# A change to a kernel

A Trainium2 kernel in raw Bass. Each change is traced through the code before it is run; then its result is given, and at the end why.

## The inputs

From the reference program:

~~~python
D_MODEL = 1024
BATCH = 1
SEQ = 128
DEPTH = 2
DEC_BATCH = 1
DEC_SEQ = 512
PAST_LEN = 128
GRID_W = 64
N_MIXERS = 2
N_ATTN_LAYERS = (DEPTH + N_MIXERS - 1) // N_MIXERS
N_POOL_LAYERS = DEPTH // N_MIXERS
N_HEADS = 8
N_KV_HEADS = 2
HEAD_DIM = 128
GROUP = N_HEADS // N_KV_HEADS
QKV_DIM = (N_HEADS + 2 * N_KV_HEADS) * HEAD_DIM
ROPE_AXIS_DIM = HEAD_DIM // 2
ROPE_THETA = 10000.0
Q_BLOCK = 128
POOL_WINDOWS = (2, 4, 8, 16)
N_POOL_GROUPS = 4
POOL_GROUP_DIM = D_MODEL // N_POOL_GROUPS
PEER_HEADS = 8
PEER_N_KEYS = 128
PEER_N_EXPERTS = PEER_N_KEYS * PEER_N_KEYS
PEER_TOPK = 16
PEER_QUERY_DIM = 256
PEER_HALF = PEER_QUERY_DIM // 2
PEER_BLOCK = 128
EPS = 1e-6
kernel_name = "hybrid_dit_gqa_pool_peer_step"
_drawn_inputs = setup_inputs
def setup_inputs(seed: int = 0) -> dict:
    key = jax.random.key(seed)
    ks = jax.random.split(key, 24)
    f32 = jnp.float32
    nrm = lambda k, shp: jax.random.normal(k, shp, f32)
    return {
        "x_prompt": nrm(ks[0], (BATCH, SEQ, D_MODEL)),
        "x_sample": nrm(ks[1], (DEC_BATCH, DEC_SEQ, D_MODEL)),
        "cache_k": nrm(ks[2], (DEC_BATCH, N_ATTN_LAYERS, PAST_LEN, N_KV_HEADS, HEAD_DIM)),
        "cache_v": nrm(ks[3], (DEC_BATCH, N_ATTN_LAYERS, PAST_LEN, N_KV_HEADS, HEAD_DIM)),
        "c": nrm(ks[4], (DEC_BATCH, D_MODEL)),
        "c_ctx": nrm(ks[5], (D_MODEL,)),
        "ada_w": nrm(ks[6], (DEPTH, D_MODEL, 6 * D_MODEL)) * (0.5 * D_MODEL ** -0.5),
        "ada_b": nrm(ks[7], (DEPTH, 6 * D_MODEL)) * 0.02,
        "norm_mix_g": 1.0 + 0.1 * nrm(ks[8], (DEPTH, D_MODEL)),
        "norm_ffn_g": 1.0 + 0.1 * nrm(ks[9], (DEPTH, D_MODEL)),
        "final_norm_g": 1.0 + 0.1 * nrm(ks[10], (D_MODEL,)),
        "attn_w_qkv": nrm(ks[11], (N_ATTN_LAYERS, D_MODEL, QKV_DIM)) * D_MODEL ** -0.5,
        "attn_q_norm_g": 1.0 + 0.1 * nrm(ks[12], (N_ATTN_LAYERS, HEAD_DIM)),
        "attn_k_norm_g": 1.0 + 0.1 * nrm(ks[13], (N_ATTN_LAYERS, HEAD_DIM)),
        "attn_w_o": nrm(ks[14], (N_ATTN_LAYERS, N_HEADS * HEAD_DIM, D_MODEL)) * (N_HEADS * HEAD_DIM) ** -0.5,
        "pool_w": nrm(ks[15], (N_POOL_LAYERS, N_POOL_GROUPS, POOL_GROUP_DIM, POOL_GROUP_DIM)) * POOL_GROUP_DIM ** -0.5,
        "pool_scale": 1.0 + 0.1 * nrm(ks[16], (N_POOL_LAYERS, D_MODEL)),
        "peer_wq": nrm(ks[17], (DEPTH, D_MODEL, PEER_HEADS * PEER_QUERY_DIM)) * D_MODEL ** -0.5,
        "peer_keys": nrm(ks[18], (DEPTH, PEER_HEADS, 2, PEER_N_KEYS, PEER_HALF)) * PEER_HALF ** -0.5,
        "peer_u": nrm(ks[19], (DEPTH, PEER_N_EXPERTS, D_MODEL)) * D_MODEL ** -0.5,
        "peer_v": nrm(ks[20], (DEPTH, PEER_N_EXPERTS, D_MODEL)),
    }
def setup_inputs(seed=0):
    import zlib
    import numpy as np
    out = dict(_drawn_inputs(seed))
    spreads = {}
    factors = {'attn_q_norm_g': 2.679}
    for name, (base, spread) in spreads.items():
        noise = np.random.default_rng([zlib.crc32(name.encode()), seed]).standard_normal(out[name].shape)
        drawn = base * np.exp(spread * noise) if base else spread * noise
        out[name] = __import__('jax').numpy.asarray(drawn.astype(out[name].dtype))
    for name, factor in factors.items():
        out[name] = (out[name] * factor).astype(out[name].dtype)
    return out
~~~

## The kernel

This version passes the check below. Parts that the changes do not touch are left out, as marked.

~~~python
from contextlib import ExitStack
import numpy as np
import concourse.bass as bass
from concourse import mybir
ALU = mybir.AluOpType
ACT = mybir.ActivationFunctionType
AX = mybir.AxisListType
F32 = mybir.dt.float32
U32 = mybir.dt.uint32
P = 128
D = 1024
K = D // P
DEPTH = 2
TS, TP = 512, 128
T = TS + TP
TILES = T // P
SEGS = ((0, TS), (TS, T))
NH, NKV, HD = 8, 2, 128
KT = (P + TS) // P
SCALE = HD ** -0.5
EPS = 1e-6
WINDOWS = (2, 4, 8, 16)
PH, NKEY, TOPK = 8, 128, 16
HP = 2 * PH
BLOCKS = ((0, 1, 16), (1, 2, 8), (3, 4, 4), (7, 9, 2))
CANDS = sum(n * w for _, n, w in BLOCKS)
NCAND = CANDS - 1
NE = NKEY * NKEY
CH = 512
NADA = 6 * D // CH
NMIX = 2 * D // CH
PAD = 8
PW = PAD + TS + 2 * PAD + TP + PAD
PSEG = ((PAD, PAD + TS), (3 * PAD + TS, 3 * PAD + T))
LOWEST = -3.0e38
GT = 2
DT = TILES - GT
TD = DT * P
NG = GT * P
RING = 8
GROUP = 8
GROUPS = NKEY // GROUP
ITERS = GROUPS // 2
ROWS = NG // ITERS
PER = ROWS // GROUP
PAIRS = NKEY // 2
XCUT = 4
XK = K // XCUT
TB = 64
HOT = 4
SLOTS = 4
HALF = PH // 2
TH = T // 2
QG = NH // 2
UNITS = 2 * TILES
CHUNKS = 4 * TILES
SCR = 3
F32R = mybir.dt.float32r
O_C = 0
O_B = O_C + 2 * K
O_G = O_B + DEPTH * 6 * K
O_H = O_G + 5 * K
O_PS = O_H + 2
N_SMALL = O_PS + K
C_ID, C_ONE, C_ROT, C_IO, C_SEL = 0, P, 2 * P, 3 * P, 4 * P
C_TH = C_SEL + 2
C_RT = C_TH + TOPK
N_RT = sum(w - 1 for w in WINDOWS)
N_CONST = C_RT + N_RT
CG = 4
CW = P // CG
ADA_FIRST = [(0, j) for j in range(NMIX)]
ADA_MID = [(0, j) for j in range(NMIX, 5 * D // CH)]
ADA_LATER = ([(0, j) for j in range(5 * D // CH, NADA)] + [(1, j) for j in range(3 * D // CH)],
             [(1, j) for j in range(5 * D // CH, NADA)])
EARLY = [("ada",) + a for a in ADA_FIRST[2:]]
ADA_POOL = [(1, j) for j in range(3 * D // CH, 5 * D // CH)]
def order_of_units():
    def norm(i):
        return [(("norm", i), "A"), (("ntok", i), "A"), (("nrow", i), "A")]
    def ada(some, i):
        return ([(("ada",) + some[i], "A")] if i < len(some) else []) + ([(("adat",) + some[i - 1], "A")] if i else [])
    first = lambda kind, j: ((kind,) + ADA_FIRST[j], "M")
    o = [first("ada", 0), first("ada", 1), first("adat", 0), (("norm", 0), "A"), first("ada", 2), (("ntok", 0), "A"),
# ... lines 85 to 118 left out
def chunk_at(t, p):
    return p if t % 2 == 0 else 3 - p
def place_of(t, j):
    return chunk_at(t, j)
def half_at(t, p):
    return p if t % 2 == 0 else 1 - p
def route_order(L):
    late = [("ada",) + a for a in ADA_LATER[L]]
    done = []
    def next_ada():
        unit = late[len(done)]
        done.append(unit)
        return [unit] + ([("adat",) + done[-2][1:]] if len(done) > 1 else [])
    def queries(t, some):
        return [("wq", L, t, chunk_at(t, p)) for p in some]
    o = queries(0, range(4)) + queries(1, range(4))
# ... lines 135 to 147 left out
def build(nc, ins, outs):
    xT_d, small_d, const_d, trig_d, ck_d, cv_d, ada_d, qkv_d, wo_d, pw_d, wq_d, keys_d, u_d, v_d, uT_d, vP_d = ins
    y_d, nk_d, nv_d = outs
    ORDER = order_of_units()
    A, Dn, Tn, Mn, Nn = {}, {}, {}, {}, {}
    BEFORE, R, R_END = {}, {}, {}
# ... lines 154 to 167 left out
    STORES, LAST_LOAD, SHARED = {}, {}, {}
# ... lines 169 to 188 left out
    CN = {c[0]: n for n, c in enumerate(chunks)}
    for unit, first_use in SHARED.items():
        CN[unit] = CN[first_use]
    with ExitStack() as ctx:
        def sb(name, shape, dt=F32, where=None):
            return (where or ctx).enter_context(nc.sbuf_tensor(name, shape, dt))
        def sem(name):
            return ctx.enter_context(nc.semaphore(name))
        bankA = [ctx.enter_context(nc.psum_tensor(f"bankA{i}", [P, 1024], F32)) for i in range(2)]
        bankD = [ctx.enter_context(nc.psum_tensor(f"bankD{i}", [P, 1024], F32)) for i in range(2)]
        gates_d = nc.dram_tensor("gates_scratch", [TD // TB, P, NKEY, TB], F32).ap()
# ... lines 200 to 218 left out
        ident = const[:, C_ID:C_ID + P]
# ... lines 220 to 224 left out
        with ExitStack() as front:
# ... lines 226 to 236 left out
                prob = sb("prob", [P, 2, KT * P], where=att)
# ... lines 238 to 249 left out
            QT, OT = qT[:, 0:NH, :], qT[:, NH:2 * NH, :]
# ... lines 251 to 253 left out
            def split_pair(flat, b):
                pair = flat[:, b * 2 * D:(b + 1) * 2 * D]
                return pair[:, 0:D], pair[:, D:2 * D]
# ... lines 257 to 334 left out
        t_free = sem("t_free")
# ... lines 336 to 352 left out
        pth_ready = sem("pth_ready")
# ... lines 354 to 414 left out
        NSPLIT = NH + NKV + 2
        QFIRST = NKV + 2
        def split_chunk(u):
            if u < QFIRST:
                return CN[("qkv", 2)]
            if u < NSPLIT:
                return CN[("qkv", (u - QFIRST) // 4)]
            return CN[("wo", (u - NSPLIT) // 4)]
        def split_source(u):
            w = wch[:, split_chunk(u) % 2, :].rearrange("p (k n) -> p k n", n=CH)
            if NKV <= u < QFIRST:
                k0 = (u - NKV) * (K // 2)
                return w[:, k0:k0 + K // 2, NKV * HD:CH]
            return w[:, :, u % 4 * P:(u % 4 + 1) * P]
        def split_parts(u):
            some = vw_split if NKV <= u < QFIRST else pw_split if u < NSPLIT else ow_split
            n = NKV * HD if NKV <= u < QFIRST else P
            return [part.rearrange("p (k n) -> p k n", n=n) for part in some[u % 2]]
        def turned_head(n):
            return bankD[0][:, n % 2 * 512:n % 2 * 512 + TS]
        def of_unit(table, n):
            h, t = divmod(n, TILES)
            i = t * QG + h % QG
            return table[:, h // QG, i:i + 1]
        def split_of(head):
            return head - NH if head >= NH else QFIRST + head
        @block.sync
        def _(sp):
            def source(name):
                if name[0] == "ada":
                    return ada_d[name[1], name[2]]
                if name[0] == "qkv":
                    return qkv_d[name[1]]
                if name[0] == "wo":
                    return wo_d[name[1]]
                if name[0] == "wq":
                    return wq_d[name[1], name[3]]
                return pw_d
            def store_gates(L, t):
                for half in range(2):
                    n = (L * DT + t) * 2 + half
                    sp.wait_ge(g_out, (n + 1) * (TB // HOT) + 2)
                    sp.dma_start(gates_d[2 * t + half], gbuf[:, half, :, :]).then_inc(stored[half], 16)
            def load_u(L, p, slot):
                sp.dma_start(uraw[:, slot, :], uT_d[L, bass.ds(p, 1)].rearrange("o p n -> (o p) n")
                             ).then_inc(uraw_ready[slot], 16)
            def load_v(L, p, slot):
                sp.dma_start(vraw[:, slot, :], vP_d[L, bass.ds(p, 1)].rearrange("o p n -> (o p) n")
                             ).then_inc(vraw_ready[slot], 16)
            def load_gates(e, slot):
                sp.dma_start(wflat[:, slot * ngp:(slot + 1) * ngp].rearrange("p (b n) -> p b n", n=4 * TB),
                             gates_d[:, :, bass.ds(e, 4), :].rearrange("b p i t -> p b (i t)")
                             ).then_inc(gp_ready[slot], 16)
            def expert_loads(L):
                def group(g, last=False):
                    for p in range(GROUP // 2):
                        q = g * GROUP + (2 * p + L * NKEY)
                        if not (last and p >= 2):
                            sp.wait_ge(ul_ready, q + (2 + 2))
                            load_u(L, g * (GROUP // 2) + (p + 2), p % 2)
                            sp.wait_ge(vl_ready, q + (2 + 2))
                            load_v(L, g * (GROUP // 2) + (p + 2), p % 2)
                        if p % 2 and not last:
                            sp.wait_ge(wm_ready, q + (2 + 4))
                            load_gates(g * GROUP + (2 * p + 6), p // 2)
# ... lines 480 to 494 left out
            for n, (name, last) in enumerate(chunks):
# ... lines 496 to 528 left out
                if n in LAST_LOAD:
                    L = LAST_LOAD[n]
# ... lines 531 to 539 left out
        def _(pool):
            pool.sem_inc(hotg_ready, 1)
            for u in range(QFIRST):
                pool.wait_ge(whi_ready, u + 1)
                hi, lo = split_parts(u)
                pool.tensor_tensor(lo, split_source(u), hi.bitcast(F32), ALU.subtract).then_inc(wlo_first, 1)
            for L in range(DEPTH):
                if L == 1:
# ... lines 548 to 573 left out
                def scale_hot(t):
                    pool.wait_ge(pickT_ready, t + 1 + L * DT)
                    with pool.Fori(0, P // HOT // SLOTS) as k:
                        for b in range(SLOTS):
                            pool.wait_ge(hot_ready, (t + L * DT) * (P // HOT) + k * SLOTS + (b + 1))
                            pool.sem_inc(pool_passed, 1)
                            t0 = k * SLOTS * HOT + b * HOT
                            pool.tensor_tensor(
                                hot[:, b, 0, :, :], hot[:, b, 0, :, :],
                                pickT[:, 2, bass.ds(t0, HOT)].unsqueeze(2).to_broadcast([P, HOT, P]),
                                ALU.mult).then_inc(hotg_ready, 1)
                def gather(table, slot, g):
                    pool.indirect_dma_start(
                        out=row_buf[slot], out_offset=None, in_=table.rearrange("l e d -> (l e) d"),
                        in_offset=bass.IndirectOffsetOnAxis(ap=idxc[:, g % 2, slot:slot + 1], axis=0),
                    ).then_inc(row_ready[slot], 16)
                def gather_ring(table, i, it, g):
                    pool.wait_ge(rows_free, it * ROWS + (g * RING + 1))
                    rows_of = bass.ds(i * ROWS + g * RING, RING) if not isinstance(i, int) else slice(
                        i * ROWS + g * RING, i * ROWS + (g + 1) * RING)
                    pool.tensor_copy(idxc[:, g % 2, :], idx[:, rows_of]).then_inc(idx_copied, 1)
                    pool.wait_ge(idx_copied, it * (ROWS // RING) + (g + 1))
                    pool.sem_inc(pool_passed, 1)
                    for j in range(RING):
                        pool.wait_ge(rows_free, it * ROWS + (g * RING + j + 1))
                        pool.sem_inc(pool_passed, 1)
                        gather(table, j, g)
# ... lines 601 to 618 left out
        def _(act):
# ... lines 620 to 623 left out
            def turn_and_score(u):
                L = u // CHUNKS
                act.wait_ge(qT_full, u + 1)
                act.copy(qTt[:, :], turned[L]).then_inc(qT_copied, 1)
                if u >= SCR:
                    act.wait_ge(sc_used, u - SCR + 1)
                act.wait_ge(sc_full, u + 1)
                act.copy(sc[:, u % SCR, :, :], scored[L].rearrange("p (c n) -> p c n", n=NKEY)).then_inc(sc_copied, 1)
            def exponent(L, t):
                act.wait_ge(gexp_in, L * TILES + t + 1)
                act.activation(gt[:, t % 2, :], gt[:, t % 2, :], ACT.Exp).then_inc(gexp_out, 1)
            def keep_gates(L, t):
                for half in range(2):
                    n0 = ((L * DT + t) * 2 + half) * (TB // HOT)
                    act.wait_ge(stored[half], 16 * (L * DT + t + 1))
                    with act.Fori(0, TB // HOT // 2) as k:
                        for b in range(2):
                            act.wait_ge(g_full, k * 2 + (n0 + b + 1 + SLOTS))
                            act.copy(gbuf[:, half, :, bass.ds(k * 2 * HOT + b * HOT, HOT)],
                                     bankD[1][:, b * 512:(b + 1) * 512].rearrange("p (t i) -> p i t", i=NKEY)
                                     ).then_inc(g_out, 1)
            def route(L):
                waiting = None
                for name in route_order(L):
                    kind = name[0]
                    if kind == "wq":
# ... lines 650 to 654 left out
                        act.wait_ge(r_full, n + 1)
                        act.copy(qtok[:, :], ring[L][n % 2]).then_inc(r_free, 1)
                        waiting = (L * TILES + name[2]) * 4 + place_of(name[2], name[3])
                        continue
                    if kind == "picks":
                        continue
                    if kind == "ada":
                        n = R[name]
                        act.wait_ge(r_full, n + 1)
                        act.copy(adar[:, name[2] % 2, :], ring[L][n % 2]).then_inc(r_free, 1)
                    elif kind == "adat":
                        n = R[name]
                        act.wait_ge(r_full, n + 1)
                        j = name[2]
                        act.copy(mod[:, name[1], j // 2, 4 * (j % 2):4 * (j % 2) + 4, :],
                                 ring[L][n % 2][:, 0:8].rearrange("p (m c) -> p m c", c=2)).then_inc(r_free, 1)
                    if waiting is not None:
# ... lines 672 to 676 left out
                    elif kind == "htok":
                        act.wait_ge(stored[1], 16 * ((L + 1) * DT + 1))
                        act.copy(hh[:, :, :], hT[:, :, 0:TD]).then_inc(split_h, 1)
                        for j in range(GT):
                            act.wait_ge(htok_full, L * GT + j + 1)
                            act.copy(htok[:, j, :], htok_bank[L][j][:, :]).then_inc(htok_ready, 1)
                exponent(L, TILES - 1)
            def experts(L):
                def split_u(q, b, c, n):
                    act.wait_ge(a_done, q + 1)
                    act.sem_inc(act_passed, 1)
                    act.wait_ge(uraw_ready[b], n * 16 + 16)
                    act.copy(uh[:, c, :], uraw[:, b, c * D:(c + 1) * D]).then_inc(uh_ready, 1)
                def group(g, last=False):
                    for c in range(GROUP):
# ... lines 692 to 700 left out
                        act.wait_ge(vraw_ready[b], n * 16 + 16)
                        act.copy(vh[:, c % 2, :], vraw[:, b, c % 2 * D:(c % 2 + 1) * D]).then_inc(vh_ready, 1)
                        act.wait_ge(wm_ready, q + 5)
                        act.copy(wh[:, c % 2, :], wt[:, c % 2, :]).then_inc(wh_ready, 1)
                        if not (last and c >= GROUP - 2):
                            split_u(q + 2, 1 - b, c % 2, n + b)
# ... lines 707 to 717 left out
                act.wait_ge(v_done, (L + 1) * NKEY + 2)
                act.copy(ytok[:, 0, :], ybank[0][:, :]).then_inc(yt_act, 1)
                act.copy(ytok[:, 2, :], ybank[2][:, :]).then_inc(yt_act, 1)
            def split_weight(u):
                n = split_chunk(u)
                act.wait_ge(chunk_ready[n % 2], 16 * (n // 2 + 1))
                act.copy(split_parts(u)[0], split_source(u)).then_inc(whi_ready, 1)
            def shift(i):
                L, half = divmod(i, 2)
                for k in range(K):
                    act.wait_ge(scaled, i * K + k + 1)
                    dst = [hhi[:, k, a:b] for a, b in SEGS] if i == 0 else [pads[:, k, q0:q1] if i == 2 else hT[:, k, a:b] for (a, b), (q0, q1) in zip(SEGS, PSEG)]
                    for c, (a, b) in enumerate(SEGS):
                        last = act.activation(dst[c], hT[:, k, a:b], ACT.Identity,
                                              bias=mod[:, L, 3 * half, k, c:c + 1])
                    last.then_inc(h_ready, 1)
                if i:
                    act.sem_inc(a_free, 1)
            act.sem_inc(gelu_ready, 2)
            act.sem_inc(g_out, 2)
            for name, cls in ORDER:
                kind = name[0]
                if kind == "experts":
                    route(name[1])
                    experts(name[1])
                if kind == "wo" and name[1] < K - 2:
                    act.wait_ge(d_full, Dn[name] + 1)
                    split_weight(NSPLIT + name[1] + 2)
                if cls == "T" and name[1] % TILES < TILES - 1:
                    h, t = divmod(name[1], TILES)
                    if t == 0 and h >= 2:
                        act.wait_ge(m_full, Mn[("pv", h - 2)] + 1)
                    act.wait_ge(t_full, Tn[name] + 1)
                    act.copy(PTh[:, h % 2, :, t * P:(t + 1) * P],
                             bankD[0][:, 0:KT * P].rearrange("p (j q) -> p j q", q=P)).then_inc(pth_ready, 1)
                if cls not in ("A", "M"):
                    continue
                n = (Mn if cls == "M" else A)[name]
                bank = bankD[1] if cls == "M" else bankA[n % 2]
                if kind == "norm":
                    i = name[1]
                    if i == 0:
                        act.wait_ge(step, 1)
                    act.activation(actg[:, 0:1], epsb[:, 0:1], ACT.Sqrt)
                    for k in range(K):
                        if i == 0:
                            act.wait_ge(x_ready[k // XK], 16)
                        if i in (1, 3):
                            act.wait_ge(d_free, Dn[("wo", k) if i == 1 else ("pool", k | 1)] + 1)
                        elif i:
                            act.wait_ge(d_free, Dn[("ob", i // 2 - 1, k)] + 1)
                        act.activation(sq[:, k, :], xT[:, k, :], ACT.Square).then_inc(sq_ready, 1)
                    act.wait_ge(a_full, n + 1)
                    act.copy(std[:, :], bank[:, 0:T]).then_inc(a_free, 1)
                    continue
                if kind == "nrow":
                    if name[1] < 4:
                        shift(name[1])
                    continue
                if kind == "score":
                    act.wait_ge(negmax_ready, name[1] + 1)
                    if name[1] >= 2:
                        act.wait_ge(t_full, Tn[("pt", name[1] - 2)] + 1)
                act.wait_ge(m_full if cls == "M" else a_full, n + 1)
                free = m_free if cls == "M" else a_free
                if kind == "ada":
                    act.copy(adar[:, name[2] % 2, :], bank[:, 0:CH]).then_inc(free, 1)
                elif kind == "adat":
                    L, j = name[1:]
                    act.copy(mod[:, L, j // 2, 4 * (j % 2):4 * (j % 2) + 4, :],
                             bank[:, 0:8].rearrange("p (m c) -> p m c", c=2)).then_inc(free, 1)
                    if name[1:] == ADA_FIRST[-1]:
# ... lines 790 to 794 left out
                elif kind == "qsum":
                    act.copy(std[:, :], bank[:, 0:T]).then_inc(m_free, 1)
                elif kind == "qtok":
                    act.activation(rq[:, name[1], :], bank[:, 0:TILES * QG], ACT.Sqrt, bias=epsb[:, 0:1],
# ... lines 799 to 815 left out
                elif kind == "proj":
                    b = name[1] % 2
                    halves = bank[:, :].rearrange("p (s n) -> p s n", n=512)[:, :, 0:TH]
                    act.activation(hsq[:, b, :].rearrange("p (s n) -> p s n", n=TH), halves, ACT.Square
                                   ).then_inc(hsq_ready, 1)
                    act.copy(qraw[:, b, :].rearrange("p (s n) -> p s n", n=TH), halves).then_inc(a_free, 1)
                    split_weight(QFIRST + name[1] - NH)
                elif kind == "hsum":
# ... lines 824 to 828 left out
                elif kind == "v":
                    dst = vA[:, 1 + name[1], :] if name[1] < TILES - 1 else vP[:, :]
                    act.copy(dst, bank[:, 0:NKV * HD]).then_inc(a_free, 1)
                elif kind == "score":
                    b = name[1] % 2
                    w = KT * P if name[1] % TILES < TILES - 1 else P
                    if name[1] == 0:
                        act.wait_ge(att_in, 48)
                        act.wait_ge(a_free, A[("v", TILES - 1)] + 1)
                        act.copy(vhi, vA[:, :, :]).then_inc(vhi_ready, 1)
                    act.activation(prob[:, b, 0:w], bank[:, 0:w], ACT.Exp, bias=smx[:, b, 1:2],
                                   scale=of_unit(rq, name[1]), accum_out=smx[:, b, 2:3]).then_inc(a_free, 1)
                elif kind == "pv":
                    act.copy(OT[:, name[1], :], bank[:, 0:T]).then_inc(m_free, 1)
                    act.wait_ge(m_free, n + 1)
                    act.copy(ohi[:, name[1], :], OT[:, name[1], :]).then_inc(ohi_ready, 1)
                    if name[1] == NH - 2:
                        act.wait_ge(rope_done, NH + NKV)
# ... lines 847 to 849 left out
        def _(v):
            steps = [0]
            def then(ins):
                steps[0] += 1
                ins.then_inc(step, 1)
                v.wait_ge(step, steps[0])
            def mark(ins):
                steps[0] += 1
                ins.then_inc(step, 1)
                return steps[0]
            def modulation(L, j0, j1, norms):
                bias = small[:, O_B + L * 6 * K:O_B + (L + 1) * 6 * K].rearrange("p (j k) -> p j k", j=6)
                last = ("adat", L, j1 * D // CH - 1)
# ... lines 863 to 878 left out
            def norm(i):
# ... lines 880 to 893 left out
                for k in range(K):
                    for c, (a, b) in enumerate(((0, T),) if i == 4 else SEGS):
                        gain = small[:, O_G + 4 * K + k:O_G + 4 * K + k + 1] if i == 4 else amod[:, L, n, k, c:c + 1]
                        last = v.scalar_tensor_tensor(out=hT[:, k, a:b], in0=xT[:, k, a:b], scalar=gain,
                                                      in1=row[:, a:b], op0=ALU.mult, op1=ALU.mult)
                    last.then_inc(y_ready if i == 4 else scaled, 1)
                if i == 0:
                    for k in range(K):
                        v.wait_ge(h_ready, k + 1)
                        for c, (a, b) in enumerate(SEGS):
                            last = v.scalar_tensor_tensor(out=hlo[:, k, a:b], in0=hT[:, k, a:b],
                                                          scalar=mod[:, 0, 0, k, c:c + 1], in1=hhi[:, k, a:b].bitcast(F32),
                                                          op0=ALU.add, op1=ALU.subtract)
                        last.then_inc(hlo_ready, 1)
            def weight_rest(u):
                v.wait_ge(whi_ready, u + 1)
                hi, lo = split_parts(u)
                v.tensor_tensor(lo, split_source(u), hi.bitcast(F32), ALU.subtract).then_inc(wlo_ready, 1)
            def head_rest(h):
                v.wait_ge(ohi_ready, h + 1)
                v.tensor_tensor(olo[:, h, :], OT[:, h, :], ohi[:, h, :].bitcast(F32), ALU.subtract).then_inc(olo_ready, 1)
            def update(name, m, gate_of, segs=SEGS, halves=False):
                n = Dn[name]
                v.wait_ge(d_full, n + 1)
                for a, b in segs:
                    c = 0 if a < TS else 1
                    o = 512 - TH if halves and a >= TH else 0
                    last = v.scalar_tensor_tensor(out=xT[:, m, a:b], in0=bankD[n % 2][:, a + o:b + o],
                                                  scalar=mod[:, gate_of[0], gate_of[1], m, c:c + 1],
                                                  in1=xT[:, m, a:b], op0=ALU.mult, op1=ALU.add)
                last.then_inc(d_free, 1)
            def attention():
                v.wait_ge(att_in, 48)
                def key_norm(j):
                    v.wait_ge(a_free, A[("hsum", NH + j)] + 1)
                    then(v.reciprocal(hstd[:, j, :], hstd[:, j, :]))
                    g = small[:, O_H + 1:O_H + 2]
                    v.scalar_tensor_tensor(out=kP[:, j, :], in0=qraw[:, j, TS:T], scalar=g, in1=hstd[:, j, TS:T],
                                           op0=ALU.mult, op1=ALU.mult)
                    v.scalar_tensor_tensor(out=qn[:, j, 0:TS], in0=qraw[:, j, 0:TS], scalar=g, in1=hstd[:, j, 0:TS],
                                           op0=ALU.mult, op1=ALU.mult).then_inc(kn_ready, 1)
                def rotary(head):
# ... lines 936 to 946 left out
                    v.wait_ge(d_free, n + 1)
                    dst = QT[:, head, 0:TS] if head < NH else kA[:, head - NH, P:KT * P]
                    v.tensor_tensor(dst, ropes[:, 0, :], ropes[:, 1, :], ALU.add).then_inc(rope_done, 1)
                def query_factors(g):
                    v.wait_ge(m_free, Mn[("qtok", g)] + 1)
                    then(v.reciprocal(rq[:, g, :], rq[:, g, :]))
                    then(v.tensor_scalar(rqn[:, g, :], rq[:, g, :], -SCALE, None, ALU.mult))
                    then(v.tensor_scalar(rq[:, g, :], rq[:, g, :], SCALE, None, ALU.mult))
                for j in range(NKV):
                    key_norm(j)
                    weight_rest(QFIRST + j)
                for j in range(NKV):
                    rotary(NH + j)
                for h in range(NH):
                    if h < NH - 2:
                        weight_rest(QFIRST + 2 + h)
                    rotary(h)
                for g in range(2):
                    query_factors(g)
                def row_max(n):
                    w = KT * P if n % TILES < TILES - 1 else P
                    u = A[("score", n)]
                    if n >= 2:
                        v.wait_ge(prob_ready, n - 1)
                    v.wait_ge(a_full, u + 1)
                    then(v.tensor_reduce(smx[:, n % 2, 0:1], bankA[u % 2][:, 0:w], AX.X, ALU.max))
                    v.tensor_scalar(smx[:, n % 2, 1:2], smx[:, n % 2, 0:1], of_unit(rqn, n), None, ALU.mult
                                    ).then_inc(negmax_ready, 1)
                def normalise(n):
                    w = KT * P if n % TILES < TILES - 1 else P
                    v.wait_ge(a_free, A[("score", n)] + 1)
                    then(v.reciprocal(smx[:, n % 2, 3:4], smx[:, n % 2, 2:3]))
                    v.tensor_scalar(prob[:, n % 2, 0:w], prob[:, n % 2, 0:w], smx[:, n % 2, 3:4], None, ALU.mult
                                    ).then_inc(prob_ready, 1)
                def keep_transposed(n):
                    h, t = divmod(n, TILES)
                    if t == 0 and h >= 2:
                        v.wait_ge(m_full, Mn[("pv", h - 2)] + 1)
                    v.wait_ge(t_full, Tn[("pt", n)] + 1)
                    if t < TILES - 1:
                        v.wait_ge(pth_ready, h * (TILES - 1) + t + 1)
                        v.tensor_tensor(PTl[:, h % 2, :, t * P:(t + 1) * P],
                                        bankD[0][:, 0:KT * P].rearrange("p (j q) -> p j q", q=P),
                                        PTh[:, h % 2, :, t * P:(t + 1) * P].bitcast(F32), ALU.subtract).then_inc(t_free, 1)
                    else:
                        v.tensor_copy(PTp[:, h % 2, :], bankD[0][:, 0:P]).then_inc(t_free, 1)
                for n in range(NH * TILES + 2):
                    if n < NH * TILES:
                        row_max(n)
                    if n == 2:
                        v.wait_ge(vhi_ready, 1)
                        v.tensor_tensor(vlo, vA[:, 0:KT - 1, :], vhi[:, 0:KT - 1, :].bitcast(F32), ALU.subtract)
                        v.tensor_tensor(vlast[:, :], vA[:, KT - 1, :], vhi[:, KT - 1, :].bitcast(F32), ALU.subtract
                                        ).then_inc(vlo_ready, 1)
                    if 1 <= n <= NH * TILES:
                        normalise(n - 1)
                    if n >= 2:
                        keep_transposed(n - 2)
                    if n % TILES == TILES - 1 and n // TILES >= 1:
                        head_rest(n // TILES - 1)
                weight_rest(NSPLIT)
                weight_rest(NSPLIT + 1)
                head_rest(NH - 1)
                modulation(0, 2, 5, (1,))
                for m in range(K):
                    update(("wo", m), m, (0, 2), ((0, TH), (TH, TS), (TS, T)), True)
                    if m < K - 2:
                        weight_rest(NSPLIT + m + 2)
            def pooling():
                v.wait_ge(pads_zeroed, 1)
                edge = C_RT
                for j, win in enumerate(WINDOWS):
                    half = win // 2
                    v.wait_ge(h_ready, 2 * K + 2 * j + 2)
                    if j:
                        v.wait_ge(pooled_ready, j)
                    centre = pads[:, 2 * j:2 * j + 2, :]
# ... lines 1024 to 1036 left out
                    edge += win - 1
                    for c, (a, b) in enumerate(SEGS):
                        q0, q1 = PSEG[c]
                        last = v.scalar_tensor_tensor(out=sq[:, 2 * j:2 * j + 2, a:b], in0=cur[:, :, q0 - half:q1 - half],
                                                      scalar=1.0 / win, in1=centre[:, :, q0:q1],
                                                      op0=ALU.mult, op1=ALU.subtract)
                    last.then_inc(pooled_ready, 1)
                    if j:
# ... lines 1045 to 1048 left out
            def routing(L):
                by_tile = lambda x: x[:, :].rearrange("p (s t) -> p t s", t=GT)
                heads = lambda x: x.rearrange("p (h k) -> p h k", k=TOPK)
                def search(t, p):
# ... lines 1053 to 1055 left out
                    found = [0] * 8
                    for some in ((0,), (1,)) if t == 0 and p == 0 else ((0, 1),):
                        sets = [(4 * j + i, j, i, i % 2, 2 * half_at(t, j) + i // 2) for j in some for i in range(4)]
                        seen, left = {}, {}
                        for n, j, i, c, h in sets:
# ... lines 1061 to 1150 left out
                def share(t):
                    g3 = heads(gt[:, t % 2, :])
                    out = g3 if t < DT else heads(by_tile(gate)[:, t - DT, :])
                    v.tensor_tensor(out, g3, gsum.unsqueeze(2).to_broadcast([P, PH, TOPK]), ALU.mult
                                    ).then_inc(routed, 1)
                def normalise(t):
                    v.wait_ge(gexp_out, L * TILES + t + 1)
                    then(v.tensor_reduce(gsum, heads(gt[:, t % 2, :]), AX.X, ALU.add))
                    then(v.reciprocal(gsum, gsum))
                    share(t)
                def row_numbers(t):
                    i1, i2 = i12[:, t % 2, 0, :], i12[:, t % 2, 1, :]
                    v.wait_ge(mask_done, L * UNITS + 2 * t + 2)
                    v.scalar_tensor_tensor(out=by_tile(idx)[:, t - DT, :], in0=i1, scalar=float(NKEY), in1=i2,
                                           op0=ALU.mult, op1=ALU.add).then_inc(idx_ready, 1)
# ... lines 1166 to 1206 left out
            def experts(L):
                def split_u(q, b, c):
                    v.wait_ge(uh_ready, q + 1)
                    v.tensor_tensor(ul[:, c, :], uraw[:, b, c * D:(c + 1) * D], uh[:, c, :].bitcast(F32), ALU.subtract
                                    ).then_inc(ul_ready, 1)
                def u_row(g, r):
                    n = (g + L * 2 * ITERS) * (ROWS // RING) + r // RING
                    v.wait_ge(row_ready[r % RING], n * 16 + 16)
                    v.tensor_tensor_reduce(out=row_buf[r % RING], in0=row_buf[r % RING], in1=htok[:, r % GT, :],
                                           scale=1.0, scalar=0.0, op0=ALU.mult, op1=ALU.add,
                                           accum_out=a8[:, r:r + 1]).then_inc(rows_free, 1)
                def v_row(g, r):
                    it = g - ITERS + (L * 2 + 1) * ITERS
                    v.wait_ge(row_ready[r % RING], (it * (ROWS // RING) + r // RING) * 16 + 16)
                    v.wait_ge(rows_free, it * ROWS + (RING + r - 1))
                    v.scalar_tensor_tensor(out=acc[:, r % GT, :], in0=row_buf[r % RING], scalar=a8[:, r:r + 1],
                                           in1=acc[:, r % GT, :], op0=ALU.mult, op1=ALU.add).then_inc(rows_free, 1)
                def group(g, row, last=False):
                    for c in range(GROUP):
# ... lines 1226 to 1232 left out
                        v.tensor_tensor(vl[:, c % 2, :], vraw[:, b, c % 2 * D:(c % 2 + 1) * D],
                                        vh[:, c % 2, :].bitcast(F32), ALU.subtract).then_inc(vl_ready, 1)
                        v.wait_ge(wh_ready, q + 1)
                        v.tensor_tensor(wl[:, c % 2, :], wt[:, c % 2, :], wh[:, c % 2, :].bitcast(F32), ALU.subtract
# ... lines 1237 to 1260 left out
                def v_group(g, last=False):
                    it = g - ITERS + (L * 2 + 1) * ITERS
                    v.wait_ge(rows_free, it * ROWS + RING)
                    i0 = (g - ITERS) * ROWS
                    v.tensor_copy(a8[:, :], actg[:, i0:i0 + ROWS] if last else actg[:, bass.ds(i0, ROWS)]
                                  ).then_inc(step, 1)
                    v.wait_ge(step, g - ITERS + (steps[0] + 1))
                    v.sem_inc(dve_passed, 1)
                    group(g, v_row, last)
# ... lines 1270 to 1304 left out
        def _(pe):
            def chunk(name, cols=CH):
                if name[1:] in ADA_POOL[:-1]:
                    i = ADA_POOL.index(name[1:])
                    pe.wait_ge(adap_ready[i], 16)
                    return adap[:, i, :].rearrange("p (k n) -> p k n", n=cols)
                if name in EARLY:
                    i = EARLY.index(name)
                    pe.wait_ge(early_ready[i], 16)
                    return early_buf[i].rearrange("p (k n) -> p k n", n=cols)
                n = CN[name]
                pe.wait_ge(chunk_ready[n % 2], 16 * (n // 2 + 1))
                return wch[:, n % 2, :].rearrange("p (k n) -> p k n", n=cols)
            def unit_at(u):
                L, t, p = u // CHUNKS, u % CHUNKS // 4, u % 4
                return ("wq", L, t, chunk_at(t, p))
            def keep_warm(n):
                for i in range(n):
                    pe.matmul(bankD[1][:, 512:1024], ident, const[:, 0:512], start=True, stop=True)
            def turn(u):
                L = u // CHUNKS
                pe.wait_ge(r_free, R[unit_at(u)] + 1)
                if u:
                    pe.wait_ge(qT_copied, u)
                for i in range(4):
                    last = pe.transpose(turned[L][:, i * P:(i + 1) * P], qtok[:, i * P:(i + 1) * P], ident)
                last.then_inc(qT_full, 1)
            def score(u):
                L = u // CHUNKS
                pe.wait_ge(keys_ready, 16 * (L + 1))
                pe.wait_ge(qT_copied, u + 1)
                if u:
                    pe.wait_ge(sc_copied, u)
                for i in range(4):
                    last = pe.matmul(scored[L][:, i * P:(i + 1) * P], qTt[:, i * P:(i + 1) * P],
                                     keys[:, 4 * unit_at(u)[3] + i, :],
                                     start=True, stop=True)
                last.then_inc(sc_full, 1)
            def gates(L, t):
                with pe.Fori(0, P // HOT // SLOTS) as k:
                    for b in range(SLOTS):
                        n = k * SLOTS + ((L * DT + t) * (P // HOT) + b)
                        pe.wait_ge(g_out, n + 1)
                        pe.wait_ge(hotg_ready, n + 2)
                        o = b % 2 * 512
                        for j in range(HOT):
                            last = pe.matmul(bankD[1][:, o + j * P:o + (j + 1) * P],
                                             hot[:, b, 1, j, :], hot[:, b, 0, j, :], start=True, stop=True)
                        last.then_inc(g_full, 1)
            def picks(L, t):
                if t == 0:
                    pe.wait_ge(d_free, Dn[("wo", K - 1) if L == 0 else ("pool", K - 1)] + 1)
                pe.wait_ge(routed, L * TILES + t + 1)
                pe.wait_ge(mask_done, L * UNITS + 2 * t + 2)
                if L * DT + t:
                    pe.wait_ge(pickT_ready, L * DT + t)
                pe.transpose(bankD[0][:, 0:P], i12[:, t % 2, 0, :], ident)
                pe.transpose(bankD[0][:, P:2 * P], i12[:, t % 2, 1, :], ident)
                pe.transpose(bankD[0][:, 2 * P:3 * P], gt[:, t % 2, :], ident).then_inc(pickT_full, 1)
            def route(L):
                waiting = None
# ... lines 1366 to 1417 left out
                def scan(q, c):
                    pe.wait_ge(gelu_ready, q + 1)
                    pe.wait_ge(ul_ready, q + 3)
                    for k in range(K):
                        hi, lo = uh[:, c, k * P:(k + 1) * P], ul[:, c, k * P:(k + 1) * P]
                        pe.matmul(abank[c], hi, hh[:, k, :], start=k == 0, stop=False)
                        pe.matmul(abank[c], hi, hl[:, k, :], start=False, stop=False)
                        last = pe.matmul(abank[c], lo, hh[:, k, :], start=False, stop=k == K - 1)
                    last.then_inc(a_done, 1)
                def spread(q, c, first, final):
                    pe.wait_ge(vl_ready, q + 3)
                    pe.wait_ge(wl_ready, q + 3)
                    for t in range(DT):
                        hi, lo = wh[:, c, t * P:(t + 1) * P], wl[:, c, t * P:(t + 1) * P]
                        for a in range(0, D, 512):
                            y = ybank[t][:, a:a + 512]
                            pe.matmul(y, hi, vh[:, c, a:a + 512], start=first, stop=False)
                            pe.matmul(y, hi, vl[:, c, a:a + 512], start=False, stop=False)
                            last = pe.matmul(y, lo, vh[:, c, a:a + 512], start=False, stop=final)
                    last.then_inc(v_done, 1)
                def group(g, first=False, last=False):
                    for c in range(GROUP):
                        q = g * GROUP + (c + L * NKEY)
                        if not (last and c == GROUP - 1):
                            scan(q + 1, (c + 1) % 2)
                        spread(q, c % 2, first and c == 0, last and c == GROUP - 1)
# ... lines 1444 to 1471 left out
            def high_part(c, bank):
                u = split_of(c)
                pe.wait_ge(whi_ready, u + 1)
                pe.wait_ge(wlo_ready, u - QFIRST + 1)
                hi, lo = split_parts(u)
                for k in range(K):
                    for w, first in ((hi, k == 0), (lo, False)):
                        for i in range(2):
                            pe.matmul(bank[:, i * 512:i * 512 + TH], w[:, k, :], hhi[:, k, i * TH:(i + 1) * TH],
                                      start=first, stop=False)
            def low_part(c, bank):
                hi = split_parts(split_of(c))[0]
                for k in range(K):
                    if c == NH:
                        pe.wait_ge(hlo_ready, k + 1)
                    for i in range(2):
                        last = pe.matmul(bank[:, i * 512:i * 512 + TH], hi[:, k, :], hlo[:, k, i * TH:(i + 1) * TH],
                                         start=False, stop=k == K - 1)
                return last
# ... lines 1491 to 1493 left out
            for name, cls in ORDER:
# ... lines 1495 to 1504 left out
                if cls == "T" and n:
                    pe.wait_ge(t_free, n)
                if cls == "M" and n:
                    pe.wait_ge(m_free, n)
# ... lines 1509 to 1540 left out
                elif kind == "nrow":
                    pe.wait_ge(rstd_ready, name[1] + 1)
                    for t in range(TILES):
                        last = pe.matmul(bank[:, t * P:(t + 1) * P], rstd[:, t:t + 1].to_broadcast([P, P]), ident,
                                         start=True, stop=True)
                elif kind == "proj":
# ... lines 1547 to 1564 left out
                elif kind == "qtok":
                    pe.wait_ge(m_free, Mn[("qsum", name[1])] + 1)
                    for t in range(TILES):
                        last = pe.matmul(bank[:, t * QG:(t + 1) * QG], std[:, t * P:(t + 1) * P], ident[:, 0:P:CW],
                                         start=True, stop=True)
                elif kind == "rot":
# ... lines 1571 to 1574 left out
                        pe.wait_ge(kn_ready, head - NH + 1)
                    last = pe.matmul(turned_head(n), rotp, qn[:, head % 2, 0:TS], start=True, stop=True)
                elif kind == "v":
                    t = name[1]
                    y = bank[:, 0:NKV * HD]
                    for k in range(K):
                        u = NKV + k // (K // 2)
                        if t == 0:
                            pe.wait_ge(whi_ready, u + 1)
                            pe.wait_ge(wlo_first, u + 1)
                        hi, lo = [part[:, k % (K // 2), :] for part in split_parts(u)]
                        tok = slice(t * P, (t + 1) * P)
                        pe.matmul(y, hhi[:, k, tok], hi, start=k == 0, stop=False)
                        pe.matmul(y, hhi[:, k, tok], lo, start=False, stop=False)
                        last = pe.matmul(y, hlo[:, k, tok], hi, start=False, stop=k == K - 1)
                elif kind == "score":
                    h, t = divmod(name[1], TILES)
                    if t == 0:
                        pe.wait_ge(rope_done, NKV + h + 1)
                    if name[1] == 0:
                        pe.wait_ge(att_in, 48)
                    kv = h // (NH // NKV)
                    q = QT[:, h, t * P:(t + 1) * P]
                    if t < TILES - 1:
                        pe.matmul(bank[:, 0:512], q, kA[:, kv, 0:512], start=True, stop=True)
                        last = pe.matmul(bank[:, 512:KT * P], q, kA[:, kv, 512:KT * P], start=True, stop=True)
                    else:
                        last = pe.matmul(bank[:, 0:P], q, kP[:, kv, :], start=True, stop=True)
                elif kind == "pt":
                    if name[1] == 0:
                        pe.wait_ge(d_free, Dn[("rot", NH - 1)] + 1)
                    pe.wait_ge(prob_ready, name[1] + 1)
                    for j in range(KT if name[1] % TILES < TILES - 1 else 1):
                        last = pe.transpose(bank[:, j * P:(j + 1) * P], prob[:, name[1] % 2, j * P:(j + 1) * P], ident)
                elif kind == "pv":
                    h = name[1]
                    kv = h // (NH // NKV)
                    pe.wait_ge(t_free, Tn[("pt", h * TILES + TILES - 1)] + 1)
                    pe.wait_ge(a_free, A[("v", TILES - 1)] + 1)
                    pe.wait_ge(vlo_ready, 1)
                    for j in range(KT):
                        cols = slice(kv * HD, (kv + 1) * HD)
                        pe.matmul(bank[:, 0:TS], vhi[:, j, cols], PTh[:, h % 2, j, :], start=j == 0, stop=False)
                        pe.matmul(bank[:, 0:TS], vhi[:, j, cols], PTl[:, h % 2, j, :], start=False, stop=False)
                        rest = vlo[:, j, cols] if j < KT - 1 else vlast[:, cols]
                        pe.matmul(bank[:, 0:TS], rest, PTh[:, h % 2, j, :], start=False, stop=j == KT - 1)
                    last = pe.matmul(bank[:, TS:T], vP[:, kv * HD:(kv + 1) * HD], PTp[:, h % 2, :], start=True, stop=True)
                elif kind == "wo":
                    m = name[1]
                    u = NSPLIT + m
                    pe.wait_ge(whi_ready, u + 1)
                    pe.wait_ge(wlo_ready, u - QFIRST + 1)
                    hi, lo = split_parts(u)
                    for h in range(NH):
                        if m == 0:
                            pe.wait_ge(ohi_ready, h + 1)
                        for w, first in ((hi, h == 0), (lo, False)):
                            for i in range(2):
                                pe.matmul(bank[:, i * 512:i * 512 + TH], w[:, h, :], ohi[:, h, i * TH:(i + 1) * TH],
                                          start=first, stop=False)
                        if m == 0:
                            pe.wait_ge(olo_ready, h + 1)
                        for i in range(2):
                            last = pe.matmul(bank[:, i * 512:i * 512 + TH], hi[:, h, :], olo[:, h, i * TH:(i + 1) * TH],
                                             start=False, stop=h == NH - 1)
                elif kind == "ob":
                    L, m = name[1:]
# ... lines 1642 to 1645 left out
                    for t in range(TILES):
                        src = ytok[:, t, m * P:(m + 1) * P] if t < DT else acc[:, t - DT, m * P:(m + 1) * P]
                        last = pe.transpose(bank[:, t * P:(t + 1) * P], src, ident)
                elif kind == "pool":
                    m = name[1]
# ... lines 1651 to 1688 left out
def kernel(x_prompt, x_sample, cache_k, cache_v, c, c_ctx, ada_w, ada_b, norm_mix_g, norm_ffn_g,
# ... lines 1690 to 1721 left out
    in_aps = [nc.dram_tensor("in_" + n, a.shape, F32, kind="ExternalInput").ap() for n, a in ins.items()]
    out_aps = [nc.dram_tensor("out_" + n, s, F32, kind="ExternalOutput").ap() for n, s in outs.items()]
# ... lines 1724 to 1730 left out
~~~

## The check

Each version is built for the chip and then run in the instruction-level simulator with its race detector on. The run must end, and the outputs must be finite and agree with the reference within bounds. A version can fail by a data race, a semaphore race, a deadlock, NaN or inf, wrong values, a read of memory that it has not written, or a refusal by the build. The simulator fills memory that was never written with NaN and refuses most reads of bytes that still belong to an earlier tile.

## Change 1, to the kernel above

~~~diff
--- before.py
+++ after.py
@@ -17,6 +17,7 @@
 SEGS = ((0, TS), (TS, T))
 NH, NKV, HD = 8, 2, 128
 KT = (P + TS) // P
+PTCUT = ((0, 3), (3, KT))
 SCALE = HD ** -0.5
 EPS = 1e-6
 WINDOWS = (2, 4, 8, 16)
@@ -748,8 +749,9 @@
                     if t == 0 and h >= 2:
                         act.wait_ge(m_full, Mn[("pv", h - 2)] + 1)
                     act.wait_ge(t_full, Tn[name] + 1)
-                    act.copy(PTh[:, h % 2, :, t * P:(t + 1) * P],
-                             bankD[0][:, 0:KT * P].rearrange("p (j q) -> p j q", q=P)).then_inc(pth_ready, 1)
+                    for i, (j0, j1) in enumerate(PTCUT):
+                        act.copy(PTh[:, h % 2, j0:j1, t * P:(t + 1) * P],
+                                 bankD[0][:, i * 512:i * 512 + (j1 - j0) * P].rearrange("p (j q) -> p j q", q=P)).then_inc(pth_ready, 1)
                 if cls not in ("A", "M"):
                     continue
                 n = (Mn if cls == "M" else A)[name]
@@ -984,10 +986,13 @@
                         v.wait_ge(m_full, Mn[("pv", h - 2)] + 1)
                     v.wait_ge(t_full, Tn[("pt", n)] + 1)
                     if t < TILES - 1:
-                        v.wait_ge(pth_ready, h * (TILES - 1) + t + 1)
-                        v.tensor_tensor(PTl[:, h % 2, :, t * P:(t + 1) * P],
-                                        bankD[0][:, 0:KT * P].rearrange("p (j q) -> p j q", q=P),
-                                        PTh[:, h % 2, :, t * P:(t + 1) * P].bitcast(F32), ALU.subtract).then_inc(t_free, 1)
+                        for i, (j0, j1) in enumerate(PTCUT):
+                            v.wait_ge(pth_ready, (h * (TILES - 1) + t) * 2 + i + 1)
+                            some = PTh[:, h % 2, j0:j1, t * P:(t + 1) * P].bitcast(F32)
+                            last = v.tensor_tensor(PTl[:, h % 2, j0:j1, t * P:(t + 1) * P],
+                                                   bankD[0][:, i * 512:i * 512 + (j1 - j0) * P].rearrange("p (j q) -> p j q", q=P),
+                                                   some, ALU.subtract)
+                        last.then_inc(t_free, 1)
                     else:
                         v.tensor_copy(PTp[:, h % 2, :], bankD[0][:, 0:P]).then_inc(t_free, 1)
                 for n in range(NH * TILES + 2):
@@ -1605,7 +1610,8 @@
                         pe.wait_ge(d_free, Dn[("rot", NH - 1)] + 1)
                     pe.wait_ge(prob_ready, name[1] + 1)
                     for j in range(KT if name[1] % TILES < TILES - 1 else 1):
-                        last = pe.transpose(bank[:, j * P:(j + 1) * P], prob[:, name[1] % 2, j * P:(j + 1) * P], ident)
+                        o = j * P if j < PTCUT[0][1] else 512 + (j - PTCUT[0][1]) * P
+                        last = pe.transpose(bank[:, o:o + P], prob[:, name[1] % 2, j * P:(j + 1) * P], ident)
                 elif kind == "pv":
                     h = name[1]
                     kv = h // (NH // NKV)
~~~

### Trace

1. The diff, hunk by hunk.
- Hunk 1 adds `PTCUT = ((0, 3), (3, KT))`; `KT = (128 + 512) // 128 = 5`, so the cuts are blocks 0..2 and 3..4.
- Hunk 2 (ACT, class "T") splits one copy `bankD[0] -> PTh` into two, from columns `i*512 ...`, each with `then_inc(pth_ready, 1)`.
- Hunk 3 (DVE, `keep_transposed`) splits the subtract into two, each after its own `pth_ready` wait; `t_free` moves to the second. It touches `PTl`, `PTh` and `bankD[0]`.
- Hunk 4 (PE, "pt") moves the transpose destinations for j = 3, 4 inside `bank`.

2. PSUM geometry. `bankD[0]` is `[P, 1024]` F32, 4096 bytes per partition. The Trainium skill, "PSUM — Partial Sum Buffer", gives a bank as 2 KiB or 512 fp32, so columns 0..511 and 512..1023 are two banks, called X and Y here. This takes the tensor as bank-aligned, which the printed matmul into `bank[:, 0:512]` of an equally sized tensor requires. The line choosing `bank` for class "T" on PE is left out; ACT and DVE read the "pt" result from `bankD[0]` after `t_full`.

3. PE offsets. `o = j*P` for j < 3, else `512 + (j-3)*P`: j = 0, 1, 2, 3, 4 gives o = 0, 128, 256, 512, 640. The last write ends at 768, inside 1024. Does any transpose cross a bank edge? 256..383 lies in X; 512..639 and 640..767 lie in Y. For t = 4 only j = 0 runs, o = 0, which matches `v.tensor_copy(PTp..., bankD[0][:, 0:P])`.

4. Are only written bytes read? i = 0 reads columns 0..383, rearranged to `[P, 3, 128]`, against `PTh[:, h%2, 0:3, ...]`. i = 1 reads 512..767 as `[P, 2, 128]` against `3:5`. Both ranges are exactly the PE writes of step 3, and block j lands at index j. Columns 384..511 are now neither written nor read by this unit. The "pv" matmuls read `PTh[:, h%2, j, :]` for j = 0..4, all still written.

5. Counts on `pth_ready`. ACT increments twice per unit with t < 4, so unit (h, t) starts from `(h*4 + t)*2`. DVE waits:
- (0,0): 1, then 2.
- (0,3): 7, then 8.
- (1,0): 9, then 10; unit (0,4) adds nothing on either side.
- (7,3): 63, then 64; the total is 8*4*2 = 64.
Every wait is reachable. `pth_ready` is incremented and waited for in the printed code only in these two places.

6. Can a wait for the odd value be met by the wrong increment? Value 2m+1 must mean copy 0 of unit m is complete. Both increments come from ACT engine instructions, attached to the copies. The same PSUM page states that the ScalarE queue is strict FIFO and that engine-attached updates fire on completion; it states completion in program order outright only for matmuls. In-order counting on one engine is what the kernel's `sq_ready` loop rests on, but that does not close the point; a residual doubt stays. Increments of the next unit cannot intrude: they follow `act.wait_ge(t_full, ...)`, which follows `pe.wait_ge(t_free, n)`, which follows DVE's second subtract.

7. New overlap: can DVE and ACT touch one bank together? After `pth_ready >= 2m+1`, DVE subtract 0 reads columns 0..383 while ACT copy 1 may be reading 512..767. That is X against Y. The cited page warns that reader against reader on the same bank and quadrant collides, even on disjoint columns, while different banks run clean. ACT's only X access in this unit is copy 0, finished by the wait. DVE's Y access, subtract 1, waits for 2m+2, which needs both copies complete. No bank is shared at any moment.

8. SBUF side of that overlap. ACT copy 1 writes `PTh[.., 3:5, t*P:(t+1)*P]` while DVE reads `PTh[.., 0:3, ...]` and writes `PTl[.., 0:3, ...]`. The j ranges are disjoint, so the bytes differ. Each read of `PTh` follows the wait for its own writer. The two subtracts write disjoint parts of `PTl` and neither reads the other's output.

9. Release of the banks to PE. The next "pt" unit waits `pe.wait_ge(t_free, n)` and writes X and Y. `t_free` still rises once per unit, 40 in all, so `Tn` counts hold. It is attached to subtract 1, which waited for both ACT copies; both ACT reads are therefore ordered before the overwrite. Subtract 0's read of X is covered only through being earlier on DVE than the signalling instruction. The VectorE queue is strict FIFO per the page of step 6, and the kernel is built on this `last.then_inc` form (for "wo", `update` reads `bankD` in three instructions and signals `d_free` on the last). "pv" waits `t_free >= Tn[("pt", h*TILES+4)] + 1`, raised by the `PTp` copy, later on DVE than all subtracts of head h, which in turn waited for all eight ACT copies.

10. Newly used columns 640..767 of `bankD[0]`: who else owns them? `turned_head(n)` uses 512..1023 for odd n; the first "pt" waits `pe.wait_ge(d_free, Dn[("rot", NH-1)] + 1)`, and "pt" already wrote 512..639 of Y under this wait. The readers of the rotated head in `rotary` are partly left out; the printed `d_free` wait is per unit, not per column. Later, "wo" writes 512..831 of `bankD[n % 2]` after `olo_ready >= h+1` waits or earlier left-out waits; its first matmuls follow `wlo_ready >= u - QFIRST + 1` for `u = NSPLIT`, raised by `weight_rest(NSPLIT)`, which DVE issues after the whole loop including `keep_transposed(39)`. `keep_warm` writes `bankD[1]` only.

11. Overwrite of `PTh`/`PTl` across heads. Both engines keep `wait_ge(m_full, Mn[("pv", h-2)] + 1)` at t = 0, ahead of the first new instruction; no wait was removed except the old single `pth_ready` one, replaced in step 5.

12. Operand legality and neighbours. ACT reads PSUM and writes SBUF; DVE takes one PSUM input, one SBUF input via `bitcast(F32)`, all from partition 0. No allocation grows. ACT's following instructions (score `Exp` on `bankA`, `prob`) share nothing with the added copy. Transposes overwrite, so the values are those of the unsplit form.

13. Weighing. Offsets, shapes and counts agree across the three engines, and every wait is reachable. No fault is certain. Possible ones rank as: a semaphore complaint on the odd `pth_ready` values (step 6), then a race report on subtract 0 against the next transposes (step 9). The riskiest new access is DVE's read of `bankD[0][:, 0:384]` beside ACT's read of `[:, 512:768]`; it is closed by the `i * 512` offset and by `v.wait_ge(pth_ready, (h*(TILES-1)+t)*2 + i + 1)`. The version is expected to pass.

Verdict before the run: it passes the check (chance of passing: 90 in 100).

### Result

The version passed the check. It also gave the right result on a Trainium2 chip.

## Why change 1 passed

A near version failed with a data race:

~~~text
PsumBankConflict: PSUM bank conflict (core 0): DVE READ(bankD0) and the earlier Activation READ(bankD0) both use PSUM bank 4, partitions 0-31, and nothing orders them: the earlier instruction is Activation instruction #93 and engine DVE is only synchronized with Activation instructions through #92.
Prior Instruction I-2324 : ACT TensorCopy out=[dt.float32r@hhi_set+1536:[[5120, 128], [512, 2], [1, 128]]] in=[dt.float32@bankD0_set+384:[[1024, 128], [1, 256]]]  update:S[pth_ready]++1
[cut]
~~~

From that version to this one:

~~~diff
--- before.py
+++ after.py
@@ -750,7 +750,7 @@
                         act.wait_ge(m_full, Mn[("pv", h - 2)] + 1)
                     act.wait_ge(t_full, Tn[name] + 1)
-                    for j0, j1 in PTCUT:
+                    for i, (j0, j1) in enumerate(PTCUT):
                         act.copy(PTh[:, h % 2, j0:j1, t * P:(t + 1) * P],
-                                 bankD[0][:, j0 * P:j1 * P].rearrange("p (j q) -> p j q", q=P)).then_inc(pth_ready, 1)
+                                 bankD[0][:, i * 512:i * 512 + (j1 - j0) * P].rearrange("p (j q) -> p j q", q=P)).then_inc(pth_ready, 1)
                 if cls not in ("A", "M"):
                     continue
@@ -991,5 +991,5 @@
                             some = PTh[:, h % 2, j0:j1, t * P:(t + 1) * P].bitcast(F32)
                             last = v.tensor_tensor(PTl[:, h % 2, j0:j1, t * P:(t + 1) * P],
-                                                   bankD[0][:, j0 * P:j1 * P].rearrange("p (j q) -> p j q", q=P),
+                                                   bankD[0][:, i * 512:i * 512 + (j1 - j0) * P].rearrange("p (j q) -> p j q", q=P),
                                                    some, ALU.subtract)
                         last.then_inc(t_free, 1)
@@ -1611,5 +1611,6 @@
                     pe.wait_ge(prob_ready, name[1] + 1)
                     for j in range(KT if name[1] % TILES < TILES - 1 else 1):
-                        last = pe.transpose(bank[:, j * P:(j + 1) * P], prob[:, name[1] % 2, j * P:(j + 1) * P], ident)
+                        o = j * P if j < PTCUT[0][1] else 512 + (j - PTCUT[0][1]) * P
+                        last = pe.transpose(bank[:, o:o + P], prob[:, name[1] % 2, j * P:(j + 1) * P], ident)
                 elif kind == "pv":
                     h = name[1]
~~~

The split lets DVE start its first subtract at `pth_ready` 2m+1, while ACT's second copy may still be reading `bankD[0]`. The deciding rule comes from the Trainium skill, "PSUM — Partial Sum Buffer": a bank holds 512 fp32 per partition, and ScalarE and VectorE reads of one bank × quadrant collide even on disjoint columns. The message applies the same rule.

The near version read `bankD[0][:, j0 * P:j1 * P]`, so ACT's second copy covered columns 384..639. The message shows it as I-2324, `bankD0_set+384` with count 256. Columns 384..511 lie in the same bank as columns 0..383. The DVE instruction is cut from the message; it is likely the first subtract, which waits only for the first copy, matching "synchronized with Activation instructions through #92" against #93.

This version starts the second cut at `i * 512`, and PE writes blocks 3 and 4 at `512 + (j - PTCUT[0][1]) * P`, columns 512..767. The overlapping reads then fall in different banks, and DVE's read of the second bank waits for 2m+2. In the original kernel the single copy also crossed both banks; the one `pth_ready` wait for the whole copy kept DVE out. The near version on a chip: not run.

The trace in hindsight. Step 7 decided it: DVE's read of columns 0..383 beside ACT's read of 512..767 falls in different banks, and the second subtract waits for both copies. The near version failed at that overlap.

The pass settles, for the checker, the doubts of step 6 (odd `pth_ready` values met by the first copy) and step 9 (first subtract covered by `last.then_inc(t_free, 1)`); the chip run gave the right result. Step 2 rested on left-out lines for PE's `bank` and on assumed bank alignment, which fits the message placing offset 384 in the bank DVE reads. Step 5 counted only printed uses of `pth_ready`; step 10 rested on the partly left-out `rotary`.

To carry over. When a PSUM evacuation is split so that a second engine starts after the first piece, map each piece's columns to 512-fp32 banks and check that pieces read at the same time by ScalarE and VectorE share no bank × quadrant; disjoint columns do not suffice.
